# A change to a kernel

A Trainium2 kernel in raw Bass. Each change is traced through the code before it is run; then its result is given, and at the end why.

## The inputs

From the reference program:

~~~python
D_MODEL = 1024
BATCH = 1
SEQ = 1024
DEPTH = 2
CONV_CH = 512
CONV_W = 3
MLA_HEADS = 8
QK_NOPE = 64
QK_ROPE = 32
V_DIM = 64
Q_RANK = 384
KV_RANK = 256
ROPE_THETA = 10000.0
ATTN_BLOCK = 128
EVEN_SPLITS = (CONV_CH, 2 * CONV_CH, 3 * CONV_CH, 3 * CONV_CH + Q_RANK, 3 * CONV_CH + Q_RANK + KV_RANK)
EVEN_IN = 3 * CONV_CH + Q_RANK + KV_RANK + QK_ROPE
EVEN_MIX = CONV_CH + MLA_HEADS * V_DIM
SG_WIDTH = 1024
SG_GROUPS = 8
SG_CHUNK = 128
N_GROUPS = 4
EXP_PER_GROUP = 8
N_EXPERTS = N_GROUPS * EXP_PER_GROUP
TOP_K = 2
D_EXPERT = 512
MOE_BLOCK = 128
PLE_DIM = 256
N_EVEN = (DEPTH + 1) // 2
N_ODD = DEPTH // 2
NORM_EPS = 1e-6
NEG_INF = -1e30
kernel_name = "hybrid_conv_mla_sgmlp_hmoe"
~~~

The reference program's inputs, by name, type and shape:

~~~text
x: float32 [1, 1024, 1024]
p: float32 [2, 1, 1024, 256]
positions: int32 [1, 1024]
norm_mix: float32 [2, 1024]
norm_ffn: float32 [2, 1024]
w_in_e: float32 [1, 1024, 2208]
conv_w: float32 [1, 3, 512]
q_norm: float32 [1, 384]
w_q_up: float32 [1, 384, 768]
kv_norm: float32 [1, 256]
w_kv_up: float32 [1, 256, 1024]
w_out_e: float32 [1, 1024, 1024]
w_in_o: float32 [1, 1024, 2048]
v_norm: float32 [1, 1024]
w_s: float32 [1, 8, 128, 128]
b_s: float32 [1, 8, 128]
w_out_o: float32 [1, 1024, 1024]
w_router_group: float32 [2, 1024, 4]
w_router_expert: float32 [2, 1024, 32]
w_gate: float32 [2, 32, 1024, 512]
w_up: float32 [2, 32, 1024, 512]
w_down: float32 [2, 32, 512, 1024]
norm_ple: float32 [2, 1024]
w_ple_gate: float32 [2, 1024, 1024]
w_ple_proj: float32 [2, 256, 1024]
final_norm: float32 [1024]
~~~

## The kernel

This version passes the check below. Parts that the changes do not touch are left out, as marked.

~~~python
from contextlib import ExitStack
import numpy as np
import concourse.bass as bass
from concourse import mybir
F32 = mybir.dt.float32
F32R = mybir.dt.float32r
I32 = mybir.dt.int32
BF16 = mybir.dt.bfloat16
ALU = mybir.AluOpType
ACT = mybir.ActivationFunctionType
AXX = mybir.AxisListType.X
P = 128
D = 1024
T = 1024
NT = T // P
KD = D // P
# ... lines 17 to 21 left out
H, NOPE, ROPE, VD = 8, 64, 32, 64
DQK = NOPE + ROPE
# ... lines 24 to 26 left out
UNIT = 2048
RING = 6
SPLIT = 4
# ... lines 30 to 38 left out
class Tally:
    def __init__(self, sem):
        self.sem, self.base, self.k = sem, 0, 0
    def inc(self, ins, n=1):
# ... lines 43 to 55 left out
class Count:
    def __init__(self, sem, base):
        self.sem, self.base = sem, base
    def __call__(self, n):
        return self.sem, n + self.base
def program(nc, A, out):
    with ExitStack() as ctx:
# ... lines 63 to 68 left out
        def count(name, total):
            c, at = counts.get(name) or (sem(name), 0)
            counts[name] = c, at + total
            return Count(c, at)
# ... lines 73 to 81 stand in the diff
        causal = keep("causal", [P, P])
        ones_b = keep("ones_b", [P, P], BF16)
# ... lines 84 to 86 left out
        ss = keep("ss", [P, NT])
        rstd = keep("rstd", [P, NT])
# ... lines 89 to 93 left out
        gain = keep("gain", [P, D])
        fence = keep("fence", [P, 10])
        ARENA = top[0]
# ... lines 97 to 102 stand in the diff
                assert self.at <= SBUF_END, (name, self.at - SBUF_END)
                return t
        banks = ctx.enter_context(nc.psum_tensor("banks", [P, 8 * 512], F32))
        def bank(b, n=1):
            return banks[:, b * 512:(b + n) * 512]
# ... lines 108 to 115 left out
        ring_full = [sem(f"ring_full{i}") for i in range(RING)]
        unit_pe = sem("unit_pe")
        unit_dve = sem("unit_dve")
        class Stream:
            def __init__(self):
                self.owner = []
                self.n_pe = self.n_dve = 0
            def dense(self, n):
                first = len(self.owner)
                for _ in range(n):
                    self.n_pe += 1
                    self.owner.append((unit_pe, self.n_pe))
                return first
            def expert(self, n):
                first = len(self.owner)
# ... lines 131 to 134 left out
            def wait_free(self, sp, u):
                if u >= RING:
                    sp.wait_ge(*self.owner[u - RING])
        stream = Stream()
        def full(eng, u):
            eng.wait_ge(ring_full[u % RING], 16 * (u // RING + 1))
        def load_unit(sp, u, src, n, parts=P):
            stream.wait_free(sp, u)
# ... lines 143 to 149 stand in the diff
                self.s_g = count("norm_gain", 16)
                self.s_ss = count("norm_squares", NT)
                self.s_mean = count("norm_mean", 2)
                self.s_root = count("norm_root", 2)
                self.s_xn = count("norm_xn", NT)
                self.s_tr = count("norm_tr", 2 * NT)
                self.s_evA = count("norm_evA", NT)
                self.s_evD = count("norm_evD", NT)
                self.s_st = [count(f"norm_store{i}", 16 * NT // self.nbuf) for i in range(self.nbuf)] \
                    if store is not None else None
                self.done = [self.s_evA(NT), self.s_evD(NT)]
            def sp(self, sp):
                if self.prior:
                    sp.wait_ge(*self.prior.s_xn(NT))
                sp.dma_start(gain[:], self.gain_row.partition_broadcast(P)).then_inc(self.s_g.sem, 16)
            def sp_store(self, sp):
                for t in range(NT):
                    sp.wait_ge(*self.s_xn(t + 1))
                    sp.dma_start(self.store[t * P:(t + 1) * P, :], self.xn[:, t % self.nbuf, :])\
                      .then_inc(self.s_st[t % self.nbuf].sem, 16)
            def act(self, act, last=None):
                def square(t):
# ... lines 172 to 188 stand in the diff
                    if t >= 1:
                        square(t - 1)
# ... lines 191 to 200 stand in the diff
                    dve.tensor_scalar(rstd[:, 4 * n:4 * n + 4], ss[:, 4 * n:4 * n + 4], 1.0 / D, EPS,
                                      ALU.mult, ALU.add).then_inc(self.s_mean.sem, 1)
# ... lines 203 to 221 stand in the diff
                mean(0)
                last(5)
                invert(0)
                dve.wait_ge(*self.s_g(16))
                scale(0)
                last(6)
                scale(1)
                last(7)
                scale(2)
                mean(1)
# ... lines 232 to 283 stand in the diff
                  .then_inc(s_x[n], 16)
            sp.dma_start(cols[:], A["cols"]).then_inc(s_load, 16)
        def setup_pool(pool):
            pool.memset(ident[:], 0.0).then_inc(pool_chain.sem, 1)
# ... lines 288 to 304 left out
        yt0 = a0("yt", [P, KD, T])
# ... lines 306 to 313 left out
        pt = xt0[:, 4:6, :]
# ... lines 315 to 319 left out
        REG = slice(64, 96)
# ... lines 321 to 331 left out
        s_wh = [sem("s_wh0"), sem("s_wh1")]
# ... lines 333 to 346 left out
        s_yte = sem("s_yte")
        def in_sp(sp):
            sp.dma_start(posi[REG, :], A["positions"].partition_broadcast(32)).then_inc(s_pos, 16)
            for n, (u, w) in enumerate(zip(in_units, IN_W)):
                src = A["w_in_kv"] if n == 1 else A["w_in_e"][4 if n == 0 else n - 2]
# ... lines 352 to 376 left out
        WQ = 3 * DQK
        def head_product(pe, dst, m, hf, b):
            rank, nk, first, step, w = ((cq, 3, 0, DQK, DQK), (ckv, 2, WQ, NOPE, NOPE))[m]
# ... lines 380 to 421 left out
        def in_act(act):
            for g, group in enumerate(GROUPS):
# ... lines 424 to 427 left out
                src = bank(g % 8)
                if group[0] == "in":
# ... lines 430 to 433 left out
                    elif n == 1:
                        dst, src = (ckv[:, b, sl], src) if b < 2 else (rt[REG, 0, sl], src[REG, :])
# ... lines 436 to 586 left out
        def att_pe(pe):
            ahead(pe, s_ptr, s_pv)
            def scores(i, n, last=False):
# ... lines 590 to 597 left out
                for c in range(0, (b + 1) * P, 512):
                    w = min(512, (b + 1) * P - c)
                    dst = bank(2 * (n % 2), 2)[:, c:c + w]
                    last = c + w == (b + 1) * P
# ... lines 602 to 642 left out
        def pt_out(eng, write, parity, s_done, i, n):
            for nn, j0, cnt, g in PT_GROUPS:
                if nn == n and g % 2 == parity:
                    eng.wait_ge(s_ptr, GT * i + (g + 2))
                    eng.wait_ge(s_pv, STEPS * i + (max(n - 1, 0) + 1))
                    write(pt[:, n % 2, j0 * P:(j0 + cnt) * P], bank(4 + g % 2)[:, 0:cnt * P]).then_inc(s_done, 1)
        def att_act(act):
            ahead(act, s_qkv, s_exp, s_pta)
            def exps(i, n):
# ... lines 652 to 656 left out
                act.activation(prob[:, n % 2, 0:w], bank(2 * (n % 2), 2)[:, 0:w], ACT.Exp,
                               bias=lrow[:, 2 * NT + b:2 * NT + b + 1],
                               accum_out=lrow[:, u * NT + b:u * NT + b + 1]).then_inc(s_exp, 1)
            def turn(i, last):
                for n in range(STEPS):
                    u, b = n // NT, n % NT
# ... lines 663 to 668 stand in the diff
            exps(0, 0)
            turns(act, turn)
        def att_dve(dve):
# ... lines 672 to 685 left out
            def turn(i, last):
                for n in range(STEPS):
                    u, b = n // NT, n % NT
# ... lines 689 to 694 stand in the diff
                        rope_step(dve, 1 - u, b - 3)
# ... lines 696 to 704 left out
        def yt_pe(pe):
            pe.wait_ge(s_o, 1 + H * NT)
            for t in range(NT):
                if t >= 2:
                    pe.wait_ge(s_yte, t - 1)
# ... lines 710 to 712 left out
        def yt_act(act):
            for t in range(NT):
                act.wait_ge(s_yt, t + 1)
# ... lines 716 to 738 stand in the diff
                tag = self.tag = f"m{l}_"
                a = Arena(tag)
                self.hi = a("hi", [P, SPLIT, UNIT], F32R)
                self.lo = a("lo", [P, SPLIT, UNIT], F32R)
# ... lines 743 to 748 left out
                self.y = a("y", [P, 2, D])
                self.xf = a("xf", [P, D])
                self.hf = a("hf", [P, F])
# ... lines 752 to 757 stand in the diff
                self.oh = b("oh", [P, 2, NT, E])
# ... lines 759 to 768 left out
                self.iot = b("iot", [P, T // P - 1])
                self.part = b("part", [P, 1])
                self.base = b("base", [P, 2, NT])
                self.q_s = b("q_s", [P, 2 * NT, P], BF16)
# ... lines 773 to 781 stand in the diff
                def S(n, total):
                    return count("moe_" + n, total)
# ... lines 784 to 795 left out
                self.s_of, self.s_ow, self.s_oi, self.s_ox, self.s_op, self.s_oa, self.s_od, self.s_oy = (
                    Count(sem(f"beyond{l}_{n}"), 0)
# ... lines 798 to 802 left out
            def tile(self, t):
                return self.s_comb(2 * t + 2)
# ... lines 805 to 857 left out
            def route_dve(self, dve):
# ... lines 859 to 887 left out
                for k in range(2):
                    m, first, oh = sm[:, 2 + k, :], sm[:, 8 + k, :], self.oh[:, k]
# ... lines 890 to 985 left out
            def full(self, eng, e, r, what, half):
                u, ur = self.unit(e, what, half), self.unit(r, what, half)
                g0, gr = self.first, self.first + self.unit(r, what, half)
                turns = gr // RING + 1
                if isinstance(e, int):
                    eng.wait_ge(ring_full[gr % RING], 16 * turns)
                else:
                    eng.wait_ge(ring_full[gr % RING], (e - r) * 16 + 16 * turns)
# ... lines 994 to 999 left out
            def sp(self, sp):
                self.over_loop(sp, lambda e, r: [self.load(sp, x, rx, w, hf)
                                                 for (x, w), (rx, _) in zip(self.steps(e), self.steps(r))
                                                 for hf in range(2)])
# ... lines 1004 to 1091 left out
                def x_hi(e, r):
                    act.wait_ge(*self.s_xtr(e + 1))
                    if not isinstance(e, int) or e >= 2:
                        act.wait_ge(*self.s_use(self.used(e - 2, "u")))
                    act.activation(self.xh[:, r % 2, :], bank(0, 2), ACT.Copy).then_inc(self.s_xh.sem, 1)
# ... lines 1097 to 1130 left out
            def dve(self, dve):
                def x_lo(e, r):
                    dve.wait_ge(*self.s_xh(e + 1))
                    dve.tensor_tensor(self.xl[:, r % 2, :], bank(0, 2), self.xh[:, r % 2, :].bitcast(F32),
                                      ALU.subtract).then_inc(self.s_xl.sem, 1)
# ... lines 1136 to 1170 left out
            def pool(self, pool):
                def gather(e):
                    self.gather(pool, idx_x[:, e:e + 1], self.xg[:, e % 2, :]).then_inc(self.s_gx[e % 2].sem, 16)
                def store(e):
# ... lines 1175 to 1195 left out
            def beyond_sp(self, sp):
                sp.wait_ge(unit_dve, stream.owner[self.first + 6 * E - 1][1])
                n = self.number(sp)
                with sp.If(n > 0):
                    with sp.Fori(0, n) as j:
                        sp.wait_ge(*self.s_of(j + 1))
                        e = sp.value_load(ov_e[0:1, bass.ds(j, 1)], min_val=0, max_val=E - 1)
                        for m, (w, q) in enumerate((("w_gate", KD), ("w_up", KD), ("w_down", F // P))):
                            src = A[w][self.l].rearrange("e (p q) n -> e p (q n)", q=q)[bass.ds(e, 1)]
# ... lines 1205 to 1275 left out
            def combine_pool(self, pool, rows):
                both = y_dram.rearrange("(k t p) d -> t p k d", k=2, p=P)
                for t in range(NT):
                    if t >= ROWS:
                        pool.wait_ge(*self.s_comb(2 * (t - ROWS + 1)))
                    pool.dma_start(rows[:, t % ROWS, :, :], both[t]).then_inc(self.s_row[t % ROWS].sem, 16)
            def combine_dve(self, dve, rows, t):
                dve.wait_ge(*self.s_row[t % ROWS](16 * (t // ROWS + 1)))
                for k in range(2):
                    if k:
                        dve.wait_ge(*self.s_comb(2 * t + 1))
                    dve.scalar_tensor_tensor(h[:, t, :], rows[:, t % ROWS, k, :],
                                             w_tok[:, k * NT + t:k * NT + t + 1], h[:, t, :],
                                             ALU.mult, ALU.add).then_inc(self.s_comb.sem, 1)
        class Ple:
# ... lines 1291 to 1320 stand in the diff
                for g in range(2 * NT):
                    t, c = divmod(g, 2)
                    if g < 2:
                        full(pe, self.proj_units + c)
# ... lines 1325 to 1331 stand in the diff
                pe.wait_ge(*self.s_pr(2 * NT))
                pe.nop().then_inc(unit_pe, 2)
            def act_proj(self, act, t):
# ... lines 1335 to 1375 stand in the diff
                self.xt = a("xt", [P, KD, T])
                self.ut = a("ut", [P, KD, T])
                self.v = a("v", [P, NT, SG])
                self.ws = a("ws", [P, SGG, P])
                self.bs = a("bs", [P, SGG, P])
                self.tmp = a("tmp", [P, 2, 512])
                self.norm = NormTranspose(A["norm_mix"][1:2, :], self.xt, self.v[:, 0:4, :], ready)
                self.units = [stream.dense(2) for _ in range(4)]
                self.s_ws, self.s_bs, self.s_mask, self.s_u, self.s_ue, self.s_v, self.s_ve, self.s_sq, self.s_r, self.s_vs, self.s_s, self.s_t, self.s_y = (
                    Count(sem("gmlp_" + n), 0) for n in ("ws", "bs", "mask", "u", "ue", "v", "ve", "sq", "r", "vs", "s", "t", "y"))
            def sp(self, sp):
                for c, u in enumerate(self.units):
# ... lines 1388 to 1394 stand in the diff
            def pool(self, pool):
                pool.wait_ge(*self.s_ws(16))
                pool.affine_select(out=self.ws[:], in_=self.ws[:], compare_op=ALU.is_ge, fill=0.0, base=0,
                                   pattern=[[0, SGG], [1, P]], channel_multiplier=-1).then_inc(self.s_mask.sem, 1)
            def pe(self, pe):
# ... lines 1400 to 1437 left out
                for g in range(SGG):
                    for hf in range(2):
# ... lines 1440 to 1446 left out
                        ins.then_inc(self.s_s.sem, 1)
            def act(self, act):
                for g in range(16):
                    b, hf = divmod(g, 2)
                    act.wait_ge(*self.s_u(g + 1))
                    act.activation(self.ut[:, b, hf * 512:(hf + 1) * 512], bank(4 + g % 4),
                                   ACT.Gelu_apprx_tanh).then_inc(self.s_ue.sem, 1)
                for n in range(16):
                    c, t = divmod(n, NT)
                    act.wait_ge(*self.s_v(n + 1))
                    act.activation(self.v[:, t, c * 512:(c + 1) * 512], bank(n % 4),
                                   ACT.Gelu_apprx_tanh).then_inc(self.s_ve.sem, 1)
                act.wait_ge(*self.s_ve(16))
                for t in range(NT):
                    act.activation(self.xt[:, t, :], self.v[:, t, :], ACT.Square,
# ... lines 1462 to 1467 stand in the diff
                dve.wait_ge(*self.s_r(2))
                dve_chain.link(dve, dve.reciprocal(rstd[:], rstd[:]))
# ... lines 1470 to 1474 left out
                for n in range(16):
# ... lines 1476 to 1478 left out
                    dve.wait_ge(*self.s_s(n + 1))
                    dve.scalar_tensor_tensor(tmp.rearrange("p (t c) -> p t c", c=P),
                                             bank(4 + n % 4).rearrange("p (t c) -> p t c", c=P),
                                             cols[:, C_VN + g:C_VN + g + 1],
                                             self.bs[:, g, :].unsqueeze(1).to_broadcast([P, 4, P]),
# ... lines 1484 to 1489 stand in the diff
                self.s_g, self.s_ss, self.s_mean, self.s_root, self.s_o, self.s_out = (
                    Count(sem("final_" + n), 0) for n in ("gain", "squares", "mean", "root", "o", "out"))
            def sp(self, sp):
                sp.wait_ge(*self.prior.s_xn(NT))
                sp.dma_start(gain[:], A["final_norm"].partition_broadcast(P)).then_inc(self.s_g.sem, 16)
                for t in range(NT):
                    sp.wait_ge(*self.s_o(t + 1))
                    sp.dma_start(out[t * P:(t + 1) * P, :], h[:, t, :]).then_inc(self.s_out.sem, 16)
                sp.wait_ge(*self.s_out(16 * NT))
            def act(self, act, last):
                def square(t):
# ... lines 1501 to 1507 stand in the diff
                    act.activation(rstd[:, 4 * n:4 * n + 4], rstd[:, 4 * n:4 * n + 4], ACT.Sqrt)\
                       .then_inc(self.s_root.sem, 1)
# ... lines 1510 to 1517 left out
            def dve(self, dve, last):
                def mean(n):
                    dve.wait_ge(*self.s_ss(4 * n + 4))
                    dve.tensor_scalar(rstd[:, 4 * n:4 * n + 4], ss[:, 4 * n:4 * n + 4], 1.0 / D, EPS,
                                      ALU.mult, ALU.add).then_inc(self.s_mean.sem, 1)
                def scale(n):
                    dve.wait_ge(*self.s_root(n // 4 + 1))
                    if n % 4 == 0:
                        dve_chain.link(dve, dve.reciprocal(rstd[:, n:n + 4], rstd[:, n:n + 4]))
                    dve.scalar_tensor_tensor(h[:, n, :], h[:, n, :], rstd[:, n:n + 1], gain[:],
                                             ALU.mult, ALU.mult).then_inc(self.s_o.sem, 1)
# ... lines 1529 to 1532 left out
                dve.wait_ge(*self.s_g(16))
# ... lines 1534 to 1540 left out
                for t in range(4, NT):
                    scale(t)
# ... lines 1543 to 1549 stand in the diff
        block = ctx.enter_context(nc.Block())
        @block.sync
        def _(sp):
            setup_sp(sp)
# ... lines 1554 to 1560 stand in the diff
                moe.norm.sp_store(sp)
                ple.norm.sp(sp)
                moe.sp(sp)
                moe.beyond_sp(sp)
                ple.sp(sp)
# ... lines 1566 to 1574 stand in the diff
            setup_pool(pool)
            for moe, ple in ((moe0, ple0), (moe1, ple1)):
                moe.iotas(pool)
# ... lines 1578 to 1583 left out
        def _(act):
            norm0.act(act)
            in_act(act)
# ... lines 1587 to 1626 stand in the diff
                pe.wait_ge(s, v)
# ... lines 1628 to 1633 left out
            for moe, ple in ((moe0, ple0), (moe1, ple1)):
                moe.norm.pe(pe)
                moe.route_pe(pe)
                moe.pe(pe)
                moe.beyond_pe(pe)
                ple.pe_proj(pe, moe)
                ple.norm.pe(pe)
                ple.pe(pe)
                if moe is moe0:
                    gate1.norm.pe(pe)
                    gate1.pe(pe)
                    out1.pe(pe)
def _panels(w, width):
# ... lines 1647 to 1653 left out
    half = ROPE // 2
# ... lines 1655 to 1691 left out
~~~

## The check

Each version is built for the chip and then run in the instruction-level simulator with its race detector on. The run must end, and the outputs must be finite and agree with the reference within bounds. A version can fail by a data race, a semaphore race, a deadlock, NaN or inf, wrong values, a read of memory that it has not written, or a refusal by the build. The simulator fills memory that was never written with NaN and refuses most reads of bytes that still belong to an earlier tile.

## Change 1, to the kernel above

~~~diff
--- before.py
+++ after.py
@@ -73,9 +73,10 @@
         top = [(nc.sbuf_base + 63) // 64 * 64]
         def keep(name, shape, dt=F32):
             t = nc.alloc_sbuf_tensor_at(name, shape, dt, offset=top[0])
-            top[0] += (int(np.prod(shape[1:])) * 4 + 31) // 32 * 32
+            top[0] += (int(np.prod(shape[1:])) * (2 if dt is BF16 else 4) + 31) // 32 * 32
             return t
         h = keep("h", [P, NT, D])
+        ring_lo = nc.alloc_sbuf_tensor_at("ring_lo", [P, RING, UNIT], F32R, offset=top[0])
         ring = keep("ring", [P, RING, UNIT])
         ident = keep("ident", [P, P])
         ones = keep("ones", [P, P])
@@ -97,6 +98,9 @@
         class Arena:
             def __init__(self, tag):
                 self.tag, self.at = tag, ARENA
+            def go(self, kib):
+                self.at = ARENA + kib * 1024
+                return self
             def __call__(self, name, shape, dt=F32):
                 t = nc.alloc_sbuf_tensor_at(f"{self.tag}_{name}", shape, dt, offset=self.at)
                 self.at += (int(np.prod(shape[1:])) * 4 + 31) // 32 * 32
@@ -143,7 +147,8 @@
             sp.dma_start(ring[:, u % RING, 0:n], src).then_inc(ring_full[u % RING], 16)
         class NormTranspose:
             prior = None
-            def __init__(self, gain_row, xt, xn, ready, store=None):
+            def __init__(self, gain_row, xt, xn, ready, store=None, product=None):
+                self.product = product
                 self.gain_row, self.xt, self.xn, self.ready, self.store = gain_row, xt, xn, ready, store
                 self.prior, NormTranspose.prior = NormTranspose.prior, self
                 self.nbuf = xn.shape[1]
@@ -172,17 +177,12 @@
                     act.wait_ge(*self.ready(t))
                     if t:
                         act.wait_ge(*self.s_ss(t))
-                    act.activation(bank(2, 2), h[:, t, :], ACT.Square, accum_out=ss[:, t:t + 1])\
+                    act.activation(bank(6, 2), h[:, t, :], ACT.Square, accum_out=ss[:, t:t + 1])\
                        .then_inc(self.s_ss.sem, 1)
                 def root(n):
                     act.wait_ge(*self.s_mean(n + 1))
                     act.activation(rstd[:, 4 * n:4 * n + 4], rstd[:, 4 * n:4 * n + 4], ACT.Sqrt)\
                        .then_inc(self.s_root.sem, 1)
-                def out(t):
-                    act.wait_ge(*self.s_tr(2 * t + 1))
-                    act.activation(self.xt[:, 0:4, t * P:(t + 1) * P],
-                                   bank(2 * (t % 2)).rearrange("p (k c) -> p k c", c=P),
-                                   ACT.Copy).then_inc(self.s_evA.sem, 1)
                 for t in range(NT):
                     if last:
                         last(t)
@@ -191,10 +191,35 @@
                     if t == 5:
                         root(0)
                 square(NT - 1)
-                out(0)
+                self.out_act(act, 0)
                 root(1)
-                for t in range(1, NT):
-                    out(t)
+                for t in range(1, 2 if self.product else NT):
+                    self.out_act(act, t)
+            def out_act(self, act, t):
+                if self.product:
+                    act.wait_ge(*self.s_tr(2 * t + 2))
+                    self.product.x_hi(act, t, bank(2 * (t % 2), 2))
+                else:
+                    act.wait_ge(*self.s_tr(2 * t + 1))
+                    act.activation(self.xt[:, 0:4, t * P:(t + 1) * P],
+                                   bank(2 * (t % 2)).rearrange("p (k c) -> p k c", c=P),
+                                   ACT.Copy).then_inc(self.s_evA.sem, 1)
+            def out_dve(self, dve, t):
+                if self.product:
+                    self.product.x_lo(dve, t, bank(2 * (t % 2), 2))
+                else:
+                    dve.wait_ge(*self.s_tr(2 * t + 2))
+                    dve.tensor_copy(self.xt[:, 4:8, t * P:(t + 1) * P],
+                                    bank(2 * (t % 2) + 1).rearrange("p (k c) -> p k c", c=P))\
+                       .then_inc(self.s_evD.sem, 1)
+            def scale(self, dve, t):
+                b = t % self.nbuf
+                if t >= self.nbuf:
+                    dve.wait_ge(*self.s_tr(2 * (t - self.nbuf + 1)))
+                    if self.s_st:
+                        dve.wait_ge(*self.s_st[b](16 * (t // self.nbuf)))
+                dve.scalar_tensor_tensor(self.xn[:, b, :], h[:, t, :], rstd[:, t:t + 1], gain[:],
+                                         ALU.mult, ALU.mult).then_inc(self.s_xn.sem, 1)
             def dve(self, dve, last=None):
                 def mean(n):
                     dve.wait_ge(*self.s_ss(4 * n + 4))
@@ -203,19 +228,7 @@
                 def invert(n):
                     dve.wait_ge(*self.s_root(n + 1))
                     dve_chain.link(dve, dve.reciprocal(rstd[:, 4 * n:4 * n + 4], rstd[:, 4 * n:4 * n + 4]))
-                def scale(t):
-                    b = t % self.nbuf
-                    if t >= self.nbuf:
-                        dve.wait_ge(*self.s_tr(2 * (t - self.nbuf + 1)))
-                        if self.s_st:
-                            dve.wait_ge(*self.s_st[b](16 * (t // self.nbuf)))
-                    dve.scalar_tensor_tensor(self.xn[:, b, :], h[:, t, :], rstd[:, t:t + 1], gain[:],
-                                             ALU.mult, ALU.mult).then_inc(self.s_xn.sem, 1)
-                def out(t):
-                    dve.wait_ge(*self.s_tr(2 * t + 2))
-                    dve.tensor_copy(self.xt[:, 4:8, t * P:(t + 1) * P],
-                                    bank(2 * (t % 2) + 1).rearrange("p (k c) -> p k c", c=P))\
-                       .then_inc(self.s_evD.sem, 1)
+                scale, out = (lambda t: self.scale(dve, t)), (lambda t: self.out_dve(dve, t))
                 last = last or (lambda t: None)
                 for t in range(5):
                     last(t)
@@ -232,52 +245,78 @@
                 out(0)
                 scale(3)
                 invert(1)
-                for t in range(1, NT):
+                for t in range(1, 2 if self.product else NT):
                     out(t)
                     if t + 3 < NT:
                         scale(t + 3)
+            def tile_dve(self, dve, t):
+                if t + 2 < NT:
+                    self.out_dve(dve, t + 2)
+                if t + 5 < NT:
+                    self.scale(dve, t + 5)
+            def transposes(self, pe, t):
+                pe.wait_ge(*self.s_xn(t + 1))
+                for half in range(2):
+                    if t >= 2:
+                        pe.wait_ge(*(self.product.s_xl if self.product else (self.s_evA, self.s_evD)[half])(t - 1))
+                    for k in range(4):
+                        ins = pe.transpose(bank(2 * (t % 2) + half)[:, k * P:(k + 1) * P],
+                                           self.xn[:, t % self.nbuf, (4 * half + k) * P:(4 * half + k + 1) * P],
+                                           ident[:])
+                    ins.then_inc(self.s_tr.sem, 1)
             def pe(self, pe):
                 for t in range(NT):
-                    pe.wait_ge(*self.s_xn(t + 1))
-                    if t == 1:
-                        pe.wait_ge(*self.s_ss(NT))
-                    for half in range(2):
-                        if t >= 2:
-                            pe.wait_ge(*(self.s_evA, self.s_evD)[half](t - 1))
-                        for k in range(4):
-                            ins = pe.transpose(bank(2 * (t % 2) + half)[:, k * P:(k + 1) * P],
-                                               self.xn[:, t % self.nbuf, (4 * half + k) * P:(4 * half + k + 1) * P],
-                                               ident[:])
-                        ins.then_inc(self.s_tr.sem, 1)
-        class TokenMajor:
-            def __init__(self, tag, xt, panels, kd, width, first_bank=4, nbanks=4):
-                self.xt, self.panels, self.kd, self.width = xt, panels, kd, width
-                self.units = [stream.dense(2) for _ in panels]
-                self.b0, self.nb = first_bank, nbanks
-                self.n = len(panels) * NT
-                self.s_mm = count("out_mm", self.n)
-                self.s_take = count("out_take", self.n)
+                    self.transposes(pe, t)
+        class TileProduct:
+            def __init__(self, panels, hi, xh, xl, taken):
+                self.panels, self.hi, self.xh, self.xl, self.taken = panels, hi, xh, xl, taken
+                self.first = stream.dense(4)
+                self.s_wh, self.s_wl = count("dense_w_hi", 4), count("dense_w_lo", 4)
+                self.s_xh, self.s_xl = count("dense_x_hi", NT), count("dense_x_lo", NT)
+                self.s_mm = count("dense_mm", 2 * NT)
             def sp(self, sp):
-                for u, src in zip(self.units, self.panels):
-                    for half in range(2):
-                        load_unit(sp, u + half, src[:, half * UNIT:(half + 1) * UNIT], UNIT)
-            def pe(self, pe, ready):
-                for s, v in ready:
-                    pe.wait_ge(s, v)
-                for c, u in enumerate(self.units):
-                    for t in range(NT):
-                        g = c * NT + t
-                        if g >= self.nb:
-                            pe.wait_ge(*self.s_take(g - self.nb + 1))
-                        for k in range(self.kd):
-                            if t == 0 and k % 4 == 0:
-                                full(pe, u + k // 4)
-                            w = ring[:, (u + k // 4) % RING, (k % 4) * 512:(k % 4 + 1) * 512]
-                            ins = pe.matmul(bank(self.b0 + g % self.nb), self.xt[:, k, t * P:(t + 1) * P], w,
-                                            start=(k == 0), stop=(k == self.kd - 1))
-                        ins.then_inc(self.s_mm.sem, 1)
-            def bank_of(self, g):
-                return bank(self.b0 + g % self.nb)
+                for n in range(4):
+                    load_unit(sp, self.first + n, self.panels[n // 2][:, n % 2 * UNIT:(n % 2 + 1) * UNIT], UNIT)
+            def slot(self, n):
+                return (self.first + n) % RING
+            def w_hi(self, act, n):
+                full(act, self.first + n)
+                act.activation(self.hi[n], ring[:, self.slot(n), :], ACT.Copy).then_inc(self.s_wh.sem, 1)
+            def w_lo(self, dve, n):
+                dve.wait_ge(*self.s_wh(n + 1))
+                dve.tensor_tensor(ring_lo[:, self.slot(n), :], ring[:, self.slot(n), :], self.hi[n].bitcast(F32),
+                                  ALU.subtract).then_inc(self.s_wl.sem, 1)
+            def x_hi(self, act, t, src):
+                if t >= 2:
+                    act.wait_ge(*self.s_mm(2 * (t - 1)))
+                act.activation(self.as_(self.xh, t, src), src, ACT.Copy).then_inc(self.s_xh.sem, 1)
+            def x_lo(self, dve, t, src):
+                dve.wait_ge(*self.s_xh(t + 1))
+                dve.tensor_tensor(self.as_(self.xl, t, src), src, self.as_(self.xh, t, src).bitcast(F32),
+                                  ALU.subtract).then_inc(self.s_xl.sem, 1)
+            def as_(self, x, t, src):
+                b = x[:, t % 2, :]
+                return b.rearrange("p (k c) -> p k c", c=P) if len(src.shape) == 3 else b
+            def pe(self, pe, t):
+                pe.wait_ge(*self.s_xl(t + 1))
+                for c in range(2):
+                    if t >= 1:
+                        pe.wait_ge(*self.taken(2 * t + c - 1))
+                    for k in range(KD):
+                        n = 2 * c + k // 4
+                        if t == 0 and k % 4 == 0:
+                            pe.wait_ge(*self.s_wl(n + 1))
+                        xs = slice(k * P, (k + 1) * P)
+                        ws = slice(k % 4 * 512, (k % 4 + 1) * 512)
+                        x_hi, x_lo = self.xh[:, t % 2, xs], self.xl[:, t % 2, xs]
+                        w_hi, w_lo = self.hi[n][:, ws], ring_lo[:, self.slot(n), ws]
+                        pe.matmul(bank(4 + c), x_hi, w_hi, start=(k == 0), stop=False)
+                        pe.matmul(bank(4 + c), x_hi, w_lo, start=False, stop=False)
+                        ins = pe.matmul(bank(4 + c), x_lo, w_hi, start=False, stop=(k == KD - 1))
+                    ins.then_inc(self.s_mm.sem, 1)
+                if t == NT - 1:
+                    pe.wait_ge(*self.s_mm(2 * NT))
+                    pe.nop().then_inc(unit_pe, 4)
         def setup_sp(sp):
             for n in range(4):
                 sp.dma_start(h[:, 2 * n:2 * n + 2, :], A["x"].rearrange("(t p) d -> p t d", p=P)[:, 2 * n:2 * n + 2, :])\
@@ -663,6 +702,8 @@
                     if not (last and n + 1 == STEPS):
                         exps(i, n + 1)
                     pt_out(act, lambda o, x: act.activation(o, x, ACT.Copy), 0, s_pta, i, n)
+                    if last and n in SPLIT_STEPS:
+                        out0.g.w_hi(act, SPLIT_STEPS.index(n))
                     if b < 4 and not (last and u == 1):
                         act.wait_ge(s_proj, 8 * i + (4 * u + b + 1))
                         head_copy(act, bank(FILL[b]), b // 2, b % 2, 1 - u).then_inc(s_qkv, 1)
@@ -689,6 +730,8 @@
                     if not (last and n + 1 == STEPS):
                         row_max(i, n + 1)
                     pt_out(dve, dve.tensor_copy, 1, s_ptd, i, n)
+                    if last and n in SPLIT_STEPS:
+                        out0.g.w_lo(dve, SPLIT_STEPS.index(n))
                     if 3 <= b < 7 and not (last and u == 1):
                         if b == 3:
                             dve.wait_ge(s_qkv, 8 * i + (4 * u + 3))
@@ -716,23 +759,41 @@
                 act.activation(yt0[:, 4:8, t * P:(t + 1) * P], bank(t % 2).rearrange("p (k c) -> p k c", c=P),
                                ACT.Copy).then_inc(s_yte, 1)
         class OutProj:
-            def __init__(self, tag, xt, w, ready):
-                self.g = TokenMajor(tag, xt, [w[c] for c in range(2)], KD, 512)
-                self.ready = ready
-            def sp(self, sp):
-                self.g.sp(sp)
+            def __init__(self, tag, xt, w, hi_at):
+                self.xt = xt
+                a = Arena(tag)
+                hi = [a.go(kib)(f"hi{n}", [P, UNIT], F32R)[:] for n, kib in enumerate(hi_at)]
+                a.go(92)
+                xh, xl = a("xh", [P, 2, D], F32R), a("xl", [P, 2, D], F32R)
+                self.s_take = count("out_take", 2 * NT)
+                self.g = TileProduct([w[0], w[1]], hi, xh, xl, self.s_take)
+            def tile(self, t):
+                return self.s_take(2 * t + 2)
+            def x(self, t):
+                return self.xt[:, :, t * P:(t + 1) * P]
             def pe(self, pe):
-                self.g.pe(pe, self.ready)
-                pe.wait_ge(*self.g.s_mm(self.g.n))
-                pe.nop().then_inc(unit_pe, 4)
-            def tile(self, t):
-                return self.g.s_take(NT + t + 1)
-            def dve(self, dve, c, t):
-                n = c * NT + t
-                dve.wait_ge(*self.g.s_mm(n + 1))
-                dve.tensor_tensor(h[:, t, c * 512:(c + 1) * 512], h[:, t, c * 512:(c + 1) * 512],
-                                  self.g.bank_of(n), ALU.add).then_inc(self.g.s_take.sem, 1)
-        out0 = OutProj("out0", yt0, A["w_out_e"], [(s_yte, NT)])
+                for t in range(NT):
+                    self.g.pe(pe, t)
+            def act(self, act, t):
+                if t + 2 < NT:
+                    self.g.x_hi(act, t + 2, self.x(t + 2))
+            def dve(self, dve, t):
+                for c in range(2):
+                    dve.wait_ge(*self.g.s_mm(2 * t + c + 1))
+                    dve.tensor_tensor(h[:, t, c * 512:(c + 1) * 512], h[:, t, c * 512:(c + 1) * 512],
+                                      bank(4 + c), ALU.add).then_inc(self.s_take.sem, 1)
+                if t + 2 < NT:
+                    self.g.x_lo(dve, t + 2, self.x(t + 2))
+        out0 = OutProj("out0", yt0, A["w_out_e"], (64, 72, 80, 16))
+        SPLIT_STEPS = (NT + 1, NT + 3, NT + 5)
+        def out0_act(act):
+            out0.g.x_hi(act, 0, out0.x(0))
+            out0.g.w_hi(act, 3)
+            out0.g.x_hi(act, 1, out0.x(1))
+        def out0_dve(dve):
+            out0.g.x_lo(dve, 0, out0.x(0))
+            out0.g.w_lo(dve, 3)
+            out0.g.x_lo(dve, 1, out0.x(1))
         class Moe:
             def __init__(self, l, ready):
                 self.l = l
@@ -752,6 +813,8 @@
                 self.ovi = a("ovi", [P, 2], I32)
                 self.xg = a("xg", [P, 2, D])
                 b = Arena(tag + "r")
+                self.xn = b("xn", [P, 4, D])
+                b.go(32)
                 self.xt = b("xt", [P, KD, T])
                 self.lgt = b("lgt", [P, T])
                 self.lg = b("lg", [P, NT, NG + E])
@@ -773,9 +836,7 @@
                 self.q_b = b("q_b", [P, 2 * NT, NB])
                 self.q_v = b("q_v", [P, 2 * NT, 2, NB], BF16)
                 self.tab = b("tab", [P, 3, NB])
-                assert b.at <= ARENA + 64 * 1024
-                b.at = ARENA + 64 * 1024
-                self.xn = b("xn", [P, 4, D])
+                assert b.at <= ARENA + 102 * 1024
                 self.ovc = b("ovc", [P, OVB, E])
                 self.ovf = b("ovf", [P, OVB + 1])
                 self.norm = NormTranspose(A["norm_ffn"][l:l + 1, :], self.xt, self.xn, ready, store=xn_dram)
@@ -1291,30 +1352,30 @@
             def __init__(self, l, ready):
                 a = Arena(f"p{l}")
                 self.l = l
-                self.xt = a("xt", [P, KD, T])
                 self.proj = a("proj", [P, NT, D])
+                xh, xl = a("xh", [P, 2, D], F32R), a("xl", [P, 2, D], F32R)
+                hi = [a(f"hi{n}", [P, UNIT], F32R)[:] for n in range(2)]
                 self.xn = a("xn", [P, 4, D])
                 self.rows = a("rows", [P, ROWS, 2, D])
-                self.sg = self.rows[:, 0, :, :].rearrange("p a (b c) -> p (a b) c", c=512)
                 self.pt = a("pt", [P, 2, T])
-                self.norm = NormTranspose(A["norm_ple"][l:l + 1, :], self.xt, self.xn, ready)
-                self.s_p, self.s_pr, self.s_pro, self.s_g, self.s_sg, self.s_mul, self.s_add = (
+                self.sg = a("sg", [P, 2, 512])
+                a.go(96)
+                hi += [a(f"hi{n}", [P, UNIT], F32R)[:] for n in (2, 3)]
+                self.s_p, self.s_pr, self.s_pro, self.s_sg, self.s_mul, self.s_add = (
                     count("ple_" + n, t) for n, t in (("p", 16), ("proj", 2 * NT), ("proj_out", 2 * NT),
-                                                      ("gate", 2 * NT), ("sigmoid", 2 * NT), ("mul", 2 * NT),
-                                                      ("add", 2 * NT)))
+                                                      ("sigmoid", 2 * NT), ("mul", 2 * NT), ("add", 2 * NT)))
                 self.proj_units = stream.dense(2)
-                self.units = [stream.dense(2) for _ in range(2)]
+                self.g = TileProduct([A["w_ple_gate"][l, c] for c in range(2)], hi, xh, xl, self.s_sg)
+                self.norm = NormTranspose(A["norm_ple"][l:l + 1, :], None, self.xn, ready, product=self.g)
             def tile(self, t):
-                return self.s_add(NT + t + 1)
+                return self.s_add(2 * t + 2)
             def sp(self, sp):
                 load_unit(sp, self.proj_units, A["w_ple_proj"][self.l, 0], 2 * 512)
                 sp.dma_start(self.pt[:], A["p_t"][self.l]).then_inc(self.s_p.sem, 16)
                 load_unit(sp, self.proj_units + 1, A["w_ple_proj"][self.l, 1], 2 * 512)
             def sp_gate(self, sp):
                 sp.wait_ge(*self.s_pr(NT))
-                for c, u in enumerate(self.units):
-                    for half in range(2):
-                        load_unit(sp, u + half, A["w_ple_gate"][self.l, c][:, half * UNIT:(half + 1) * UNIT], UNIT)
+                self.g.sp(sp)
             def pe_proj(self, pe, moe):
                 pe.wait_ge(*moe.s_odone(1))
                 pe.wait_ge(*self.s_p(16))
@@ -1325,7 +1386,7 @@
                     if g >= 4:
                         pe.wait_ge(*self.s_pro(g - 3))
                     for k in range(2):
-                        ins = pe.matmul(bank(4 + g % 4), self.pt[:, k, t * P:(t + 1) * P],
+                        ins = pe.matmul(bank(g % 4), self.pt[:, k, t * P:(t + 1) * P],
                                         ring[:, (self.proj_units + c) % RING, k * 512:(k + 1) * 512],
                                         start=(k == 0), stop=(k == 1))
                     ins.then_inc(self.s_pr.sem, 1)
@@ -1335,41 +1396,40 @@
                 for c in range(2):
                     g = 2 * t + c
                     act.wait_ge(*self.s_pr(g + 1))
-                    act.activation(self.proj[:, t, c * 512:(c + 1) * 512], bank(4 + g % 4), ACT.Copy)\
+                    act.activation(self.proj[:, t, c * 512:(c + 1) * 512], bank(g % 4), ACT.Copy)\
                        .then_inc(self.s_pro.sem, 1)
             def pe(self, pe):
-                for s, v in self.norm.done:
-                    pe.wait_ge(s, v)
-                for c, u in enumerate(self.units):
-                    for t in range(NT):
-                        g = c * NT + t
-                        if g < 4:
-                            pe.wait_ge(*self.s_pro(2 * NT - 3 + g))
-                        else:
-                            pe.wait_ge(*self.s_sg(g - 3))
-                        for k in range(KD):
-                            if t == 0 and k % 4 == 0:
-                                full(pe, u + k // 4)
-                            ins = pe.matmul(bank(4 + g % 4), self.xt[:, k, t * P:(t + 1) * P],
-                                            ring[:, (u + k // 4) % RING, (k % 4) * 512:(k % 4 + 1) * 512],
-                                            start=(k == 0), stop=(k == KD - 1))
-                        ins.then_inc(self.s_g.sem, 1)
-                    pe.wait_ge(*self.s_g((c + 1) * NT))
-                    pe.nop().then_inc(unit_pe, 2)
-            def act(self, act, c, t):
-                g = c * NT + t
-                act.wait_ge(*self.s_g(g + 1))
-                if g >= 4:
-                    act.wait_ge(*self.s_add(g - 3))
-                act.activation(self.sg[:, g % 4, :], bank(4 + g % 4), ACT.Sigmoid).then_inc(self.s_sg.sem, 1)
-            def dve(self, dve, c, t):
-                g = c * NT + t
-                hs = h[:, t, c * 512:(c + 1) * 512]
-                dve.wait_ge(*self.s_sg(g + 1))
-                dve.tensor_tensor(self.sg[:, g % 4, :], self.sg[:, g % 4, :], self.proj[:, t, c * 512:(c + 1) * 512],
-                                  ALU.mult).then_inc(self.s_mul.sem, 1)
-                dve.wait_ge(*self.s_mul(g + 1))
-                dve.tensor_tensor(hs, hs, self.sg[:, g % 4, :], ALU.add).then_inc(self.s_add.sem, 1)
+                pe.wait_ge(*self.s_pro(2 * NT))
+                self.norm.transposes(pe, 0)
+                for t in range(NT):
+                    if t + 1 < NT:
+                        self.norm.transposes(pe, t + 1)
+                    self.g.pe(pe, t)
+            def split_act(self, act):
+                for n in range(4):
+                    self.g.w_hi(act, n)
+            def split_dve(self, dve):
+                for n in range(4):
+                    self.g.w_lo(dve, n)
+            def act(self, act, t):
+                for c in range(2):
+                    g = 2 * t + c
+                    act.wait_ge(*self.g.s_mm(g + 1))
+                    if g >= 2:
+                        act.wait_ge(*self.s_add(g - 1))
+                    act.activation(self.sg[:, c, :], bank(4 + c), ACT.Sigmoid).then_inc(self.s_sg.sem, 1)
+                if t + 2 < NT:
+                    self.norm.out_act(act, t + 2)
+            def dve(self, dve, t):
+                for c in range(2):
+                    g = 2 * t + c
+                    hs = h[:, t, c * 512:(c + 1) * 512]
+                    dve.wait_ge(*self.s_sg(g + 1))
+                    dve.tensor_tensor(self.sg[:, c, :], self.sg[:, c, :], self.proj[:, t, c * 512:(c + 1) * 512],
+                                      ALU.mult).then_inc(self.s_mul.sem, 1)
+                    dve.wait_ge(*self.s_mul(g + 1))
+                    dve.tensor_tensor(hs, hs, self.sg[:, c, :], ALU.add).then_inc(self.s_add.sem, 1)
+                self.norm.tile_dve(dve, t)
         class SpatialGate:
             def __init__(self, ready):
                 a = Arena("mix1")
@@ -1388,7 +1448,7 @@
                     for half in range(2):
                         load_unit(sp, u + half, A["w_in_o"][c][:, half * UNIT:(half + 1) * UNIT], UNIT)
             def sp_small(self, sp):
-                sp.wait_ge(*self.norm.prior.s_tr(2 * NT))
+                sp.wait_ge(*self.norm.prior.product.s_mm(2 * NT))
                 sp.dma_start(self.ws[:], A["w_s_t"]).then_inc(self.s_ws.sem, 16)
                 sp.dma_start(self.bs[:].rearrange("p g t -> p (g t)"), A["b_s"].partition_broadcast(P))\
                   .then_inc(self.s_bs.sem, 16)
@@ -1462,6 +1522,14 @@
                                    accum_out=ss[:, t:t + 1]).then_inc(self.s_sq.sem, 1)
                 act.wait_ge(*self.s_r(1))
                 act.activation(rstd[:], rstd[:], ACT.Sqrt).then_inc(self.s_r.sem, 1)
+                for n in range(2):
+                    out1.g.w_hi(act, n)
+                act.wait_ge(*self.s_s(16))
+                for n in range(2, 4):
+                    out1.g.w_hi(act, n)
+                act.wait_ge(*self.s_y(16))
+                for t in range(2):
+                    out1.g.x_hi(act, t, out1.x(t))
             def dve(self, dve):
                 dve.wait_ge(*self.s_sq(NT))
                 dve.tensor_scalar(rstd[:], ss[:], 1.0 / SG, EPS, ALU.mult, ALU.add).then_inc(self.s_r.sem, 1)
@@ -1484,6 +1552,12 @@
                                              ALU.mult, ALU.add).then_inc(self.s_t.sem, 1)
                     dve.wait_ge(*self.s_t(n + 1))
                     dve.tensor_tensor(uts, uts, tmp, ALU.mult).then_inc(self.s_y.sem, 1)
+                    if n in (0, 8):
+                        out1.g.w_lo(dve, n // 8)
+                for n in range(2):
+                    out1.g.w_lo(dve, n + 2)
+                for t in range(2):
+                    out1.g.x_lo(dve, t, out1.x(t))
         class Final:
             def __init__(self, ready):
                 self.ready, self.prior = ready, NormTranspose.prior
@@ -1501,7 +1575,7 @@
                     act.wait_ge(*self.ready(t))
                     if t:
                         act.wait_ge(*self.s_ss(t))
-                    act.activation(bank(2, 2), h[:, t, :], ACT.Square, accum_out=ss[:, t:t + 1])\
+                    act.activation(bank(6, 2), h[:, t, :], ACT.Square, accum_out=ss[:, t:t + 1])\
                        .then_inc(self.s_ss.sem, 1)
                 def root(n):
                     act.wait_ge(*self.s_mean(n + 1))
@@ -1543,7 +1617,7 @@
         moe0 = Moe(0, out0.tile)
         ple0 = Ple(0, moe0.tile)
         gate1 = SpatialGate(ple0.tile)
-        out1 = OutProj("out1", gate1.ut, A["w_out_o"], [gate1.s_y(16)])
+        out1 = OutProj("out1", gate1.ut, A["w_out_o"], (16, 24, 64, 72))
         moe1 = Moe(1, out1.tile)
         ple1 = Ple(1, moe1.tile)
         final = Final(ple1.tile)
@@ -1554,7 +1628,7 @@
             norm0.sp(sp)
             in_sp(sp)
             att_sp(sp)
-            out0.sp(sp)
+            out0.g.sp(sp)
             for moe, ple in ((moe0, ple0), (moe1, ple1)):
                 moe.norm.sp(sp)
                 moe.route_sp(sp)
@@ -1566,9 +1640,9 @@
                 ple.sp_gate(sp)
                 if moe is moe0:
                     gate1.norm.sp(sp)
+                    gate1.sp(sp)
                     gate1.sp_small(sp)
-                    gate1.sp(sp)
-                    out1.sp(sp)
+                    out1.g.sp(sp)
             final.sp(sp)
         @block.gpsimd
         def _(pool):
@@ -1587,40 +1661,38 @@
             values_out(act, lambda o, x: act.activation(o, x, ACT.Copy), 0, s_va)
             att_act(act)
             yt_act(act)
-            for moe, ple in ((moe0, ple0), (moe1, ple1)):
-                moe.norm.act(act)
+            out0_act(act)
+            for moe, ple, out_proj in ((moe0, ple0, out0), (moe1, ple1, out1)):
+                moe.norm.act(act, lambda t: out_proj.act(act, t))
                 moe.route_act(act)
                 moe.act(act)
                 moe.beyond_act(act)
                 ple.norm.act(act, lambda t: ple.act_proj(act, t))
-                for t in range(NT):
-                    ple.act(act, 0, t)
+                ple.split_act(act)
                 if moe is moe0:
-                    gate1.norm.act(act, lambda t: ple.act(act, 1, t))
+                    gate1.norm.act(act, lambda t: ple.act(act, t))
                     gate1.act(act)
                 else:
-                    final.act(act, lambda t: ple.act(act, 1, t))
+                    final.act(act, lambda t: ple.act(act, t))
         @block.vector
         def _(dve):
             norm0.dve(dve)
             in_dve(dve)
             values_out(dve, dve.tensor_copy, 1, s_vd)
             att_dve(dve)
+            out0_dve(dve)
             for moe, ple, out_proj in ((moe0, ple0, out0), (moe1, ple1, out1)):
-                for t in range(NT):
-                    out_proj.dve(dve, 0, t)
-                moe.norm.dve(dve, lambda t: out_proj.dve(dve, 1, t))
+                moe.norm.dve(dve, lambda t: out_proj.dve(dve, t))
                 moe.route_dve(dve)
                 moe.dve(dve)
                 moe.beyond_dve(dve)
                 ple.norm.dve(dve, lambda t: moe.combine_dve(dve, ple.rows, t))
-                for t in range(NT):
-                    ple.dve(dve, 0, t)
+                ple.split_dve(dve)
                 if moe is moe0:
-                    gate1.norm.dve(dve, lambda t: ple.dve(dve, 1, t))
+                    gate1.norm.dve(dve, lambda t: ple.dve(dve, t))
                     gate1.dve(dve)
                 else:
-                    final.dve(dve, lambda t: ple.dve(dve, 1, t))
+                    final.dve(dve, lambda t: ple.dve(dve, t))
         @block.tensor
         def _(pe):
             for s, v in CONSTS:
~~~

### Trace

**Step 1, the hunks in order.**
- `keep` sizes BF16 by 2 bytes. `ring_lo` (F32R) is placed at the same offset as `ring`.
- `Arena.go` sets an absolute KiB offset.
- `NormTranspose` gains `product`. Squares move from banks 2-3 to banks 6-7. `out` is split into `out_act`/`out_dve`, `scale` becomes a method, `tile_dve` and `transposes` are new, and the PE wait on `s_ss(NT)` is dropped.
- `TokenMajor` becomes `TileProduct`: 4 units, hi/lo split, banks 4-5, counts `dense_*`.
- Attention's last turn calls `out0.g.w_hi`/`w_lo` at steps 9, 11 and 13.
- `OutProj` places hi pieces by KiB, with xh/xl at 92 to 108, and works tile by tile.
- `Moe` moves xn to 0-16 KiB and xt to 32-64 KiB.
- `Ple` drops `xt`, interleaves transposes with the product, moves proj to banks 0-3, and gives its norm `xt=None, product=self.g`.
- `SpatialGate` calls out1's splits, and `sp_small` waits on the product.
- `Final` squares into banks 6-7. The engine programs are reordered, with `gate1.sp` before `sp_small`.

**Step 2, ring_lo over ring.** `w_lo` reads `ring[:, slot, :]` and writes the same bytes elementwise as F32R. It waits `s_wh(n + 1)`, so ScalarE's read in `w_hi` is over. PE reads `ring_lo` only after `s_wl(n+1)`. The next load into the slot waits for the owner count raised by `pe.nop().then_inc(unit_pe, 4)`. The Trainium skill's PSUM page warns that a nop does not wait for earlier engine work, but `pe.wait_ge(*self.s_mm(2 * NT))` stands before it.

**Step 3, out0 by tile.** At t=0, PE waits `s_xl(1)`, then `s_wl(1..4)`; `out0_act` supplies x_hi(0), w_hi(3), x_hi(1), and `out0_dve` the matching lows. Tile 1, c=0 waits `s_take(1)` before bank 4, and c=1 waits `s_take(2)` before bank 5. For tile 2, `x_hi` waits `s_mm(2)`, which tile 0 gives. For tile 7, x_hi and x_lo are issued in `last(5)`; PE waits `s_xl(8)`. No cycle appears. Squares in banks 6-7 share no bank with 4-5.

**Step 4, moe norm buffers against out0.** xn at 0-16 KiB is disjoint from hi at 16-24 and 64-88 and from xh/xl at 92-108. The position of `yt0` and the waits in `moe.iotas` are left out. In the old layout moe1's `iot` lay past 36 KiB, inside `gate1.ut` (32-64), so some wait had to cover out1's reads; which one is not visible. No finding is taken from it.

**Step 5, Ple memory.** proj is 0-32 KiB, xh 32-40, xl 40-48, hi0/hi1 48-64, xn 64-80, rows from 80, then pt and sg, and hi2/hi3 at 96-112. `ROWS` is left out. If it is 3, pt is at 104-112 and sg at 112-116, clear of hi3. rows and pt are dead when `split_act` runs: ScalarE has passed `ready(7)`, that is `s_comb(16)`, and `s_pr(16)`. If it were 2, sg would meet hi3; that cannot be decided here.

**Step 6, Ple product order.** PE runs transposes(0), transposes(1), g.pe(0), transposes(2), g.pe(1), and so on. transposes(2) needs `s_xn(3)` and `s_xl(1)`, both given inside `ple.norm.dve`. g.pe(2) needs `s_xl(3)`: `ple.act(0)` calls out_act(2), which waits `s_tr(6)` from transposes(2), and its x_hi waits `s_mm(2)`. transposes(5) needs `s_xn(6)` from `tile_dve(0)`'s scale(5). transposes(7), at t=6, needs `s_xn(8)` from `tile_dve(2)` and `s_xl(6)` from `tile_dve(3)`. Ple itself advances to its end.

**Step 7, rstd and gain across Ple and gate1.** Ple's scale(5..7) run in gate1's last(0..2), before mean(0), which follows last(4). The gain reload waits for the prior norm's `s_xn(NT)`. Both close.

**Step 8, are all the shared counts still filled?** `count` returns `Count(c, at)` and stores `at + total`, so each user's base assumes that every earlier user delivered its full total. For the norm these lines are unchanged and unconditional: `self.s_evA = count("norm_evA", NT)` and `self.s_evD = count("norm_evD", NT)`. Construction order gives norm0 base 0, moe0 base 8, ple0 base 16, gate1 base 24, moe1 base 32.

Who increments them for ple0? In `out_act` the product branch calls only `self.product.x_hi(...)`, which raises `s_xh`; `s_evA` is raised only in the else branch. `out_dve` is alike: the product branch raises `s_xl`, not `s_evD`. ple0 therefore reserves 8 on each and adds 0.

**Step 9, following gate1.** After norm0 and moe0 the evA semaphore stands at 16, and ple0 leaves it there. gate1's norm has no product. transposes(0) and transposes(1) need no ev wait. ScalarE's out(0) and out(1) raise evA to 18, and VectorE likewise raises evD to 18. transposes(2) with half 0 executes `pe.wait_ge(*(... (self.s_evA, self.s_evD)[half])(t - 1))`, which is `s_evA(1)` = 1 + 24 = 25. ScalarE's out(2) waits `s_tr(5)` of gate1, which only transposes(2) can give. The value 25 is never reached. PE, ScalarE and VectorE stop there, and SP stops behind them.

Could another place fill the gap? The `norm_ev*` names are used only by `NormTranspose`, and the whole constructor is printed across listing and diff. moe0 precedes ple0, so its base 8 is met and the run does reach gate1.

**Step 10, the other counts.** `dense_w_hi/lo` 4 each, `dense_x_hi/lo` 8 each, `dense_mm` 16, `out_take` 16, `ple_sigmoid/mul/add` 16 each: all are filled. `norm_tr` is raised 16 times in Ple by `transposes`. Only the two ev counts fall short.

**Step 11, SP reordering.** `gate1.sp` before `sp_small` waits for gate1's early units to be freed, and PE frees them without ws as far as is visible. This is secondary to step 9.

**Step 12, weighing.** The open places are `ROWS`, the waits in `iotas` and the position of `yt0`; each is possible but not shown as a fault. The shortfall of 8 on `norm_evA` and `norm_evD` holds on every schedule and stops PE at gate1's third token tile. The forecast is a deadlock.

Verdict before the run: it deadlocks (chance of passing: 3 in 100).

### Result

The version failed with a data race.

~~~text
PsumBankConflict: PSUM bank conflict (core 0): PE WRITE(banks) and the earlier Activation READ(banks) both use PSUM bank 0, partitions 0-31, and nothing orders them: the earlier instruction is Activation instruction #578 and engine PE is only synchronized with Activation instructions through #577.
Prior Instruction I-2362 : ACT Activation wait:S[ple_proj]>=13 out=[dt.float32@p0_proj_120_set+6144:[[8192, 128], [1, 512]]] in=[dt.float32@banks_set:[[4096, 128], [1, 512]], 0, 1, 0] func=ActivationFunctionType.Copy  update:S[ple_proj_out]++1
Current Instruction I-7765 :  PE Matmult wait:S[norm_xn]>=17 out=[dt.float32@banks_set:[[4096, 128], [1, 128]]] in=[dt.float32@ident_52_set:[[128, 128], [1, 128]], dt.float32@p0_xn_125_set:[[4096, 128], [1, 128]]] start_tensor_calc=True stop_tensor_calc=True is_transpose=True tile_size=(128, 128) tile_position=(0, 0) 
~~~

## Trying a fix

PE's current instruction is a transpose into bank 0 waiting `norm_xn>=17`: ple0's first tile, at base 16. ScalarE's earlier read waits `ple_proj>=13`, so g = 12 and `bank(g % 4)` is bank 0. The change moved projection to banks 0-3 and put transposes inside `Ple.pe`, behind `s_pro(2 * NT)`, but the PE program still calls `ple.norm.pe(pe)` first. After `pe_proj`, PE has waited only to `s_pro(12)`, g = 11: through ScalarE #577, not #578. That stale call would also repeat all transposes. Removing it leaves the intended interleaved ones; adding a wait there would keep the duplicates. Separately, as steps 8 and 9 found, ple0 reserves eight `norm_evA` and `norm_evD` increments and gives none, which would stop gate1. A product norm must reserve zero.

~~~diff
--- before.py
+++ after.py
@@ -159,6 +159,6 @@
                 self.s_xn = count("norm_xn", NT)
                 self.s_tr = count("norm_tr", 2 * NT)
-                self.s_evA = count("norm_evA", NT)
-                self.s_evD = count("norm_evD", NT)
+                self.s_evA = count("norm_evA", 0 if product else NT)
+                self.s_evD = count("norm_evD", 0 if product else NT)
                 self.s_st = [count(f"norm_store{i}", 16 * NT // self.nbuf) for i in range(self.nbuf)] \
                     if store is not None else None
@@ -1710,5 +1710,4 @@
                 moe.beyond_pe(pe)
                 ple.pe_proj(pe, moe)
-                ple.norm.pe(pe)
                 ple.pe(pe)
                 if moe is moe0:
~~~

`Ple.pe` now waits for all 16 projection copies before any transpose writes banks 0-3, and `norm_tr` rises exactly 16 times. The evacuation bases become 0, 8, 16 for gate1 and 24 for moe1, matching the increments. No memory moves. The remaining risk lies in code that the run has not reached: the size `ROWS`, the left-out waits in `moe.iotas` against out1's pieces, and gate1's left-out PE lines. A pass is likelier than not. Chance of passing: 77 in 100.

The patched version passed the check.

The pass confirms the two edits together; neither was run alone, nor was the patched version run on a chip. The patch cures both faults and gives up no overlap. One reading is false: "through ScalarE #577" is not g = 11. `root(0)` lies between that copy and g = 12, so #577 is `root(0)`, reached through `norm_xn`. "would also repeat all transposes" is false too, since PE would hang at `transposes(4)`. ple0's `self.done` now names counts that gate1 fills; no printed line waits on it.

## Why change 1 failed

Two engines need ordering per bank and quadrant, by the message and the Trainium skill's PSUM page; if the accesses overlap, a chip raises `PSUM_COLLISION`. Before the change, projections used banks 4-7 and transposes banks 0-3. The second fault's rule: `count` advances the base by the reserved total, so every user that another follows must deliver exactly that total. With less, a later user can wait for a value never reached; with more, a later wait can pass too early.

The trace in hindsight. Step 6 went wrong: "PE runs transposes(0), transposes(1), g.pe(0)". It read the body of `Ple.pe` and assumed that this was all PE runs there, though the printed tensor block still has `ple.norm.pe(pe)` before `ple.pe(pe)`. By the code, the stale call would itself hang at `transposes(4)`: it needs `s_xl(3)`, `x_hi(2)` needs `s_mm(2)`, and that product is issued only later.

Step 10's "`norm_tr` is raised 16 times in Ple by `transposes`" is false for the same reason: the PE program holds 32 such raises for each `Ple`. Also false are step 6's "Ple itself advances to its end", step 9's "the run does reach gate1" and step 12's claim that the shortfall "stops PE at gate1's third token tile", since PE would stop in the stale call. For that reason step 9's "PE, ScalarE and VectorE stop there" and step 10's "all are filled" and "Only the two ev counts fall short" are false as well: with PE held in ple0's stale call, ple0's `dense_mm` and `ple_sigmoid`, for two, would stay short. The forecast deadlock was not what the run reported. No step compared the new projection banks 0-3 with the transposes' banks against `s_pro(12)`.

The shortfall of 8 on `norm_evA` and `norm_evD` follows from the code. No run showed it alone; the patched version reserves 0 on each for a product norm.

To carry over. When a change moves a helper's work into another method, read each engine's unchanged call list for the old call, and recheck the bank waits at its place. This matters most when the same change also moves a neighbouring product onto those banks.
